# A change to a kernel

A Trainium2 kernel in Tile for eight cores. Each change is traced through the code before it is run; then its result is given, and at the end why.

## The inputs

From the reference program:

~~~python
D_MODEL = 1024
BATCH = 1
SEQ = 512
DEPTH = 1
CHUNK = 64
D_MIX = D_MODEL
D_A = D_MIX // 2
D_B = D_MIX - D_A
H_A = 8
DH_A = D_A // H_A
H_B = 8
DH_B = D_B // H_B
SGU_BLOCK = 128
Q_BLOCK = 128
D_FF = 2816
N_SUB = 3
OFF_Z_A = 0
OFF_Q = 2 * D_A
OFF_K = OFF_Q + D_B
OFF_V = OFF_K + D_B
OFF_F = OFF_V + D_B
N_IN = OFF_F + H_B
EPS = 1e-6
NEG_INF = -1e30
kernel_name = 'hybrid_sgu_fox_macaron_block'
_first_inputs = setup_float32
_narrow_inputs = setup_float32
_drawn_inputs = setup_float32
def setup_float32(seed: int = 0) -> dict:
    key = jax.random.key(0)
    ks = jax.random.split(key, 20)
    f32 = jnp.float32
    n = lambda k, shape, s: jax.random.normal(k, shape, f32) * s
    return {
        'x': n(ks[0], (BATCH, SEQ, D_MODEL), 1.0),
        'c': n(ks[1], (BATCH, D_MODEL), 1.0),
        'w_ada': n(ks[2], (DEPTH, D_MODEL, N_SUB * 3 * D_MODEL), 0.1 * D_MODEL ** -0.5),
        'b_ada': n(ks[3], (DEPTH, N_SUB * 3 * D_MODEL), 0.01),
        'norm_pre_g': 1.0 + n(ks[4], (DEPTH, N_SUB, D_MODEL), 0.02),
        'norm_post_g': 1.0 + n(ks[5], (DEPTH, N_SUB, D_MODEL), 0.02),
        'ffn_w_gate': n(ks[6], (DEPTH, 2, D_MODEL, D_FF), D_MODEL ** -0.5),
        'ffn_w_up': n(ks[7], (DEPTH, 2, D_MODEL, D_FF), D_MODEL ** -0.5),
        'ffn_w_down': n(ks[8], (DEPTH, 2, D_FF, D_MODEL), D_FF ** -0.5),
        'w_in': n(ks[9], (DEPTH, D_MODEL, N_IN), D_MODEL ** -0.5),
        'sgu_ln_g': 1.0 + n(ks[10], (DEPTH, D_A), 0.02),
        'sgu_ln_b': n(ks[11], (DEPTH, D_A), 0.02),
        'sgu_w': n(ks[12], (DEPTH, H_A, SGU_BLOCK, SGU_BLOCK), SGU_BLOCK ** -0.5),
        'sgu_b': 1.0 + n(ks[13], (DEPTH, H_A, SGU_BLOCK), 0.02),
        'fox_b_f': 2.0 + n(ks[14], (DEPTH, H_B), 0.5),
        'gnorm_a_g': 1.0 + n(ks[15], (DEPTH, D_A), 0.02),
        'gnorm_b_g': 1.0 + n(ks[16], (DEPTH, D_B), 0.02),
        'w_out': n(ks[17], (DEPTH, D_MIX, D_MODEL), D_MIX ** -0.5),
    }
def setup_float32(seed=0):
    import zlib
    import numpy as np
    out = dict(_first_inputs(seed))
    spreads = {}
    factors = {'norm_post_g': 2.973,
     'sgu_ln_g': 8.0,
     'sgu_ln_b': 8.0,
     'sgu_b': 7.465,
     'gnorm_a_g': 5.815,
     'gnorm_b_g': 5.674}
    for name, (base, spread) in spreads.items():
        noise = np.random.default_rng([zlib.crc32(name.encode()), seed]).standard_normal(out[name].shape)
        drawn = base * np.exp(spread * noise) if base else spread * noise
        out[name] = __import__('jax').numpy.asarray(drawn.astype(out[name].dtype))
    for name, factor in factors.items():
        out[name] = (out[name] * factor).astype(out[name].dtype)
    return out
def setup_float32(seed=0):
    out = dict(_narrow_inputs(seed))
    wider = {'sgu_ln_g': 6.95, 'sgu_ln_b': 6.8, 'sgu_b': 6.5, 'gnorm_a_g': 4.9, 'gnorm_b_g': 4.91}
    for name, times in wider.items():
        mean = out[name].mean()
        out[name] = (mean + times * (out[name] - mean)).astype(out[name].dtype)
    return out
def setup_float32(seed=0):
    import zlib
    import numpy as np
    out = dict(_drawn_inputs(seed))
    spreads = {}
    factors = {}
    for name, (base, spread) in spreads.items():
        noise = np.random.default_rng([zlib.crc32(name.encode()), seed]).standard_normal(out[name].shape)
        drawn = base * np.exp(spread * noise) if base else spread * noise
        out[name] = __import__('jax').numpy.asarray(drawn.astype(out[name].dtype))
    for name, factor in factors.items():
        out[name] = (out[name] * factor).astype(out[name].dtype)
    return out
def setup_inputs():
    return {k: jnp.asarray(v).astype(jnp.bfloat16) for k, v in setup_float32(0).items()}
~~~

## The kernel

This version passes the check below.

~~~python
from concourse import mybir, dve_ops
import concourse.bass as bass
AF = mybir.ActivationFunctionType
OP = mybir.AluOpType
AX = mybir.AxisListType
BF = mybir.dt.bfloat16
F32 = mybir.dt.float32
ALL = ("core_a", "core_b", "hbm")
GRP = [list(range(8))]
EPS = 1e-6
NCH = 2
CT = 512 // NCH
OWN = CT // 8
NT = CT // 128
FW = OWN * 8
INFO = mybir.DependencyInfo(mybir.DependencyClass.Sync, mybir.DependencyReason.DATA)
def input_shard_spec():
    return {
        "c": (None, ALL),
        "w_ada": (None, ALL, None),
        "ffn_w_gate": (None, None, None, ALL),
        "ffn_w_up": (None, None, None, ALL),
        "ffn_w_down": (None, None, ALL, None),
        "sgu_ln_g": (None, ALL),
        "sgu_ln_b": (None, ALL),
        "sgu_w": (None, ALL, None, None),
        "sgu_b": (None, ALL, None),
        "fox_b_f": (None, ALL),
    }
def kernel(tc, ins, outs):
    nc = tc.nc
    PE, ACT, DVE, POOL, SP = nc.tensor, nc.scalar, nc.vector, nc.gpsimd, nc.sync
    out = outs[0]
    from contextlib import ExitStack
    with ExitStack() as es:
        cp = es.enter_context(tc.sbuf_pool(name="const", bufs=1))
        wp = es.enter_context(tc.sbuf_pool(name="work", bufs=2))
        w1 = es.enter_context(tc.sbuf_pool(name="work1", bufs=1))
        ps_gu = es.enter_context(tc.psum_pool(name="psgu", bufs=3))
        ps_dn = es.enter_context(tc.psum_pool(name="psdn", bufs=2))
        ps_y = es.enter_context(tc.psum_pool(name="psy", bufs=1))
        ps_st = es.enter_context(tc.psum_pool(name="psst", bufs=1))
        ps_m = es.enter_context(tc.psum_pool(name="psm", bufs=1))
        def after(load, ins):
            tc.add_manual_dep(load.ins, ins.ins.name, INFO, reason="load order")
        ACT.preload_act_table_set("natural_log_exp_and_others")
        cT = cp.tile([128, 1], BF, name="cT")
        wada = cp.tile([128, 9216], BF, name="wada")
        vecn = cp.tile([128, 128], BF, name="vecn")
        xn = [cp.tile([128, 1024], BF, name=f"xn{t}") for t in range(4)]
        wg = [cp.tile([128, 8, 352], BF, name=f"wg{s}") for s in range(2)]
        wu = [cp.tile([128, 8, 352], BF, name=f"wu{s}") for s in range(2)]
        wd = [cp.tile([128, 3, 1024], BF, name=f"wd{s}") for s in range(2)]
        xo = cp.tile([8 * 8, 1024], BF, name="xo")
        FT = [(0, 128), (128, 128), (256, 96)]
        def load_x(t, e):
            return e.dma_start(out=xn[t][:], in_=ins["x"][0, t * 128:(t + 1) * 128, :])
        def load_gu(w, key, s, k0, k1, e):
            return e.dma_start(out=w[s][:, k0:k1, :], in_=ins[key][0, s, k0 * 128:k1 * 128, :].rearrange("(k p) f -> p k f", p=128))
        def load_d(s, part, e):
            if part == 0:
                return e.dma_start(out=wd[s][:, 0:2, :], in_=ins["ffn_w_down"][0, s, 0:256, :].rearrange("(k p) d -> p k d", p=128))
            return e.dma_start(out=wd[s][0:96, 2, :], in_=ins["ffn_w_down"][0, s, 256:352, :])
        ACT.dma_start(out=cT[:], in_=ins["c"][0, :].rearrange("(p o) -> p o", o=1))
        load_x(0, SP)
        load_x(1, SP)
        SP.dma_start(out=wada[:, 0:2048], in_=ins["w_ada"][0, :, 0:2048])
        ACT.dma_start(out=vecn[0:72, :], in_=ins["b_ada"][0, :].rearrange("(r c) -> r c", c=128))
        ACT.dma_start(out=vecn[72:96, :], in_=ins["norm_pre_g"][0].rearrange("s (r c) -> (s r) c", c=128))
        load_gu(wg, "ffn_w_gate", 0, 0, 4, SP)
        ident = cp.tile([128, 128], BF, name="ident")
        ones = cp.tile([1, 128], BF, name="ones")
        c10 = cp.tile([128, 128], BF, name="c10")
        blk = cp.tile([128, 128], BF, name="blk")
        maskn = cp.tile([128, 128], BF, name="maskn")
        tri = cp.tile([128, 128], F32, name="tri")
        onesf = cp.tile([128, 128], F32, name="onesf")
        epsf = cp.tile([128, 1], F32, name="epsf")
        POOL.memset(ident[:], 0.0)
        POOL.affine_select(ident[:], ident[:], [[-1, 128]], OP.not_equal, 1.0, base=0, channel_multiplier=1)
        POOL.memset(maskn[:], 0.0)
        POOL.affine_select(maskn[:], maskn[:], [[-1, 128]], OP.is_ge, -1e30, base=0, channel_multiplier=1)
        DVE.memset(onesf[:], 1.0)
        POOL.affine_select(tri[:], onesf[:], [[1, 128]], OP.is_ge, 0.0, base=0, channel_multiplier=-1)
        DVE.memset(ones[:], 1.0)
        DVE.memset(epsf[:], EPS)
        DVE.memset(c10[:], 2.0 ** -10)
        DVE.memset(blk[:], 0.0)
        DVE.memset(blk[0:64, 0:64], 2.0 ** -9)
        DVE.memset(blk[64:128, 64:128], 2.0 ** -9)
        def rsqrt(v, n, tag, scale=1.0):
            l = wp.tile([128, n], F32, name=f"rl{tag}")
            r = wp.tile([128, n], F32, name=f"rr{tag}")
            ACT.activation(l[:], v, AF.Ln, scale=scale, bias=epsf[:, 0:1])
            ACT.activation(r[:], l[:], AF.Exp, scale=-0.5)
            return r
        def sigmoid(o, x, scale=1.0):
            ACT.activation(o, x, AF.Exp, scale=-scale)
            ACT.activation(o, o, AF.Ln, bias=1.0)
            ACT.activation(o, o, AF.Exp, scale=-1.0)
        vecT = cp.tile([128, 128], F32, name="vecT")
        mods = cp.tile([128, 72], F32, name="mods")
        Ssc = [cp.tile([128, 8], F32, name=f"S{s}") for s in range(3)]
        Gsc = [cp.tile([128, 8], F32, name=f"G{s}") for s in range(3)]
        scb = cp.tile([128, 1], BF, name="scb")
        def ada(b0, b1, tag):
            n = b1 - b0
            mp = ps_m.tile([128, n], F32, name="m")
            for b in range(b0, b1):
                PE.matmul(mp[:, b - b0:b - b0 + 1], wada[:, b * 128:(b + 1) * 128], scb[:], start=True, stop=True)
            mine = cp.tile([128, n], F32, name=f"adam{tag}")
            allm = cp.tile([128, 8, n], F32, name=f"adaa{tag}")
            DVE.tensor_copy(mine[:], mp[:])
            with tc.collective(replica_groups=GRP, shared_outs=[allm[:]], sems=1, stream="a") as cc:
                k = cc.remote_dma_broadcast_einops(allm[:], mine[:], remote_sem=cc.sems[0], repeat="R p f -> S p R f")
                cc.wait_inc(cc.sems[0], k, acquire=[allm[:]])
            yield cc
            DVE.tensor_reduce(mods[:, b0:b1], allm[:].rearrange("p r f -> p f r"), AX.X, OP.add)
            DVE.tensor_add(mods[:, b0:b1], mods[:, b0:b1], vecT[:, b0:b1])
            yield
        def mod_scale(s):
            c0 = (s * 3 + 1) * 8
            DVE.scalar_tensor_tensor(Ssc[s][:], mods[:, c0:c0 + 8], 1.0, vecT[:, 72 + 8 * s:80 + 8 * s], OP.add, OP.mult)
        def mod_gate(s):
            c0 = (s * 3 + 2) * 8
            DVE.scalar_tensor_tensor(Gsc[s][:], mods[:, c0:c0 + 8], 1.0, vecT[:, 96 + 8 * s:104 + 8 * s], OP.add, OP.mult)
        def shift(s):
            return mods[:, s * 24:s * 24 + 8]
        th_c = cp.tile([128, 1], F32, name="th_c")
        sigmoid(th_c[:], cT[:])
        DVE.tensor_mul(scb[:], th_c[:], cT[:])
        hT0 = [cp.tile([128, 8, CT], BF, name=f"hT0_{ch}") for ch in range(NCH)]
        def xstat(ch):
            ssq = wp.tile([128, NT], F32, name="ssq")
            j0 = w1.tile([128, 1024], BF, name="junk0")
            j1 = w1.tile([128, 1024], BF, name="junk1")
            a, b = xn[ch * NT], xn[ch * NT + 1]
            ACT.activation(j0[:], a[:], AF.Square, accum_out=ssq[:, 0:1])
            DVE.custom_op(dve_ops.TENSOR_TENSOR_REDUCE, out=j1[:], in0=b[:], in1=b[:], s0=0.0, s1=1.0, accum_out=ssq[:, 1:2])
            r = rsqrt(ssq[:], NT, "x", 1.0 / 1024)
            ACT.activation(a[:], a[:], AF.Copy, scale=r[:, 0:1])
            DVE.tensor_scalar(b[:], b[:], r[:, 1:2], None, OP.mult)
        def xtrans(ch):
            tps = []
            for d4 in range(0, 8, 4):
                tp = ps_dn.tile([128, 4, CT], BF, name="dn")
                for t in range(NT):
                    for dd in range(4):
                        PE.transpose(tp[:, dd, t * 128:(t + 1) * 128], xn[ch * NT + t][:, (d4 + dd) * 128:(d4 + dd + 1) * 128], ident[:])
                tps.append(tp)
            return tps
        def xmod(ch, tps):
            for dt in range(8):
                src = tps[dt // 4][:, dt % 4, :]
                if dt % 2 == 0:
                    DVE.tensor_scalar(hT0[ch][:, dt, :], src, Ssc[0][:, dt:dt + 1], mods[:, dt:dt + 1], OP.mult, OP.add)
                else:
                    ACT.activation(hT0[ch][:, dt, :], src, AF.Identity, scale=Ssc[0][:, dt:dt + 1], bias=mods[:, dt:dt + 1])
        xstat(0)
        ga = ada(0, 16, "a")
        cca = next(ga)
        tps = xtrans(0)
        vps = ps_st.tile([128, 128], BF, name="st")
        PE.transpose(vps[:, 0:96], vecn[0:96, :], ident[0:96, 0:96])
        DVE.tensor_copy(vecT[:, 0:96], vps[:, 0:96])
        for l in (load_gu(wg, "ffn_w_gate", 0, 4, 8, SP), load_gu(wu, "ffn_w_up", 0, 0, 4, SP),
                  load_gu(wu, "ffn_w_up", 0, 4, 8, SP), load_x(2, SP), load_x(3, SP), load_d(0, 0, SP), load_d(0, 1, SP)):
            after(l, cca.last_trigger) if False else None
        next(ga)
        mod_scale(0)
        xmod(0, tps)
        vecm = cp.tile([32, 128], BF, name="vecm")
        SP.dma_start(out=vecm[0:24, :], in_=ins["norm_post_g"][0].rearrange("s (r c) -> (s r) c", c=128))
        SP.dma_start(out=vecm[24:32, 0:64], in_=ins["gnorm_b_g"][0, :].rearrange("(r c) -> r c", c=64))
        SP.dma_start(out=vecm[24:32, 64:128], in_=ins["gnorm_a_g"][0, :].rearrange("(r c) -> r c", c=64))
        pid = SP.partition_id()
        for ch in range(NCH):
            SP.dma_start(out=xo[ch * OWN:(ch + 1) * OWN, :], in_=ins["x"][0, bass.ds(pid * OWN + ch * CT, OWN), :])
        SP.dma_start(out=wada[:, 2048:5632], in_=ins["w_ada"][0, :, 2048:5632])
        SP.dma_start(out=wada[:, 5632:9216], in_=ins["w_ada"][0, :, 5632:9216])
        win = cp.tile([128, 8, 321], BF, name="win")
        wsn = cp.tile([128, 128], BF, name="wsn")
        lng = cp.tile([128, 64], BF, name="lng")
        lnb = cp.tile([128, 64], BF, name="lnb")
        sgub = cp.tile([1, 128], BF, name="sgub")
        bfb = cp.tile([128, 1], BF, name="bfb")
        wout = cp.tile([128, 8, 1024], BF, name="wout")
        wsT = cp.tile([128, 128], BF, name="wsT")
        def loads_mix(dep):
            wsrc = ins["w_in"][0]
            ls = []
            ls.append(SP.dma_start(out=win[:, :, 320:321], in_=wsrc[:, bass.ds(pid + 2560, 1)].rearrange("(k p) f -> p k f", p=128)))
            for j, off in ((3, 512), (4, 2048), (0, 1024), (1, 0), (2, 1536)):
                ls.append(SP.dma_start(out=win[:, :, j * 64:(j + 1) * 64], in_=wsrc[:, bass.ds(pid * 64 + off, 64)].rearrange("(k p) f -> p k f", p=128)))
            ls.append(SP.dma_start(out=wsn[:], in_=ins["sgu_w"][0, 0]))
            ls.append(SP.dma_start(out=lng[:], in_=ins["sgu_ln_g"][0:1, :].to_broadcast([128, 64])))
            ls.append(SP.dma_start(out=lnb[:], in_=ins["sgu_ln_b"][0:1, :].to_broadcast([128, 64])))
            ls.append(SP.dma_start(out=sgub[:], in_=ins["sgu_b"][0]))
            ls.append(SP.dma_start(out=bfb[:], in_=ins["fox_b_f"][0:1, :].to_broadcast([128, 1])))
            after(ls[0], dep)
        def loads_out(half, dep):
            for q in range(half * 4, half * 4 + 4, 2):
                for p0, r0 in ((64, 0), (0, 512)):
                    l = SP.dma_start(out=wout[p0:p0 + 64, q:q + 2, :], in_=ins["w_out"][0, r0 + q * 64:r0 + (q + 2) * 64, :].rearrange("(r c) d -> c r d", c=64))
                    after(l, dep)
        def loads_ffn2(which, dep):
            if which == 0:
                ls = [load_gu(wg, "ffn_w_gate", 1, 0, 4, SP), load_gu(wg, "ffn_w_gate", 1, 4, 8, SP)]
            elif which == 1:
                ls = [load_gu(wu, "ffn_w_up", 1, 0, 4, SP), load_gu(wu, "ffn_w_up", 1, 4, 8, SP)]
            else:
                ls = [load_d(1, 0, SP), load_d(1, 1, SP)]
            for l in ls:
                after(l, dep)
        def ffn(s, ch, rhs, gate_first=False):
            actT = wp.tile([128, 3, CT], BF, name="actT")
            gus = {}
            def mm(ft, j):
                f0, fm = FT[ft]
                if ft not in gus:
                    gus[ft] = ps_gu.tile([128, 2, CT], F32, name="gu")
                w = (wg, wu)[j][s]
                for k in range(8):
                    m = PE.matmul(gus[ft][0:fm, j, :], w[:, k, f0:f0 + fm], rhs(k), start=k == 0, stop=k == 7)
                return m
            def act(ft):
                fm = FT[ft][1]
                gu = gus[ft]
                th = wp.tile([128, CT], F32, name="th")
                gt = wp.tile([128, CT], F32, name="gt")
                sigmoid(th[0:fm, :], gu[0:fm, 0, :])
                DVE.tensor_mul(gt[0:fm, :], th[0:fm, :], gu[0:fm, 0, :])
                DVE.tensor_mul(actT[0:fm, ft, :], gt[0:fm, :], gu[0:fm, 1, :])
            if gate_first:
                for ft in range(3):
                    mm(ft, 0)
                for ft in range(3):
                    m = mm(ft, 1)
                    act(ft)
                    yield m
            else:
                for ft in range(3):
                    mm(ft, 0)
                    yield None
                    m = mm(ft, 1)
                    act(ft)
                    yield m
            part = wp.tile([128, 8, 8, OWN], BF, name="part")
            recv = wp.tile([128, 8, FW], BF, name="recv")
            for dp in range(4):
                dn = ps_dn.tile([128, 2, CT], F32, name="dn")
                for j in range(2):
                    dt = dp * 2 + j
                    for ft, (f0, fm) in enumerate(FT):
                        m = PE.matmul(dn[:, j, :], wd[s][0:fm, ft, dt * 128:(dt + 1) * 128], actT[0:fm, ft, :], start=ft == 0, stop=ft == 2)
                o = part[:, :, dp * 2:dp * 2 + 2, :].rearrange("p s t c -> p t s c")
                i = dn[:].rearrange("p t (s c) -> p t s c", c=OWN)
                if dp % 2 == 0:
                    e = ACT.activation(o, i, AF.Copy)
                else:
                    e = DVE.tensor_copy(o, i)
                if dp < 3:
                    yield m
            with tc.collective(replica_groups=GRP, shared_outs=[recv[:]], sems=1, stream=ch) as cc:
                k = cc.remote_dma_broadcast_einops(recv[:], part[:].rearrange("p s t c -> p s (t c)"), remote_sem=cc.sems[0], rearrange="R p S f -> S p R f")
                cc.wait_inc(cc.sems[0], k, acquire=[recv[:]])
            recvs[(s, ch)] = recv
            yield e
        recvs = {}
        def bc_tok(v8):
            return v8.unsqueeze(2).to_broadcast([128, 8, OWN])
        def bc_dt(r):
            return r.unsqueeze(1).to_broadcast([128, 8, OWN])
        def colsum(sq, lhs):
            st = ps_st.tile([128, OWN], F32, name="st")
            for dt in range(8):
                PE.matmul(st[:], lhs[:], sq[:, dt, :], start=dt == 0, stop=dt == 7)
            return st
        def reduce_recv(s, ch):
            y = ps_y.tile([128, 8, OWN], F32, name="y")
            for r in range(8):
                PE.matmul(y[:].rearrange("p t c -> p (t c)"), ident[:], recvs[(s, ch)][:, r, :], start=r == 0, stop=r == 7)
            return y
        xcur = {}
        hgs = {}
        def exchange(s, ch, y, cmat, half):
            x = xcur[(s, ch)]
            sq = wp.tile([128, 8, OWN], BF, name="sq")
            yG = wp.tile([128, 8, OWN], F32, name="yG")
            ACT.activation(sq[:], y[:], AF.Square)
            DVE.scalar_tensor_tensor(yG[:], y[:], half, bc_tok(Gsc[s][:]), OP.mult, OP.mult)
            yield
            st = colsum(sq, cmat)
            yield
            r = rsqrt(st[:], OWN, "n")
            t = wp.tile([128, 8, OWN], F32, name="yt")
            DVE.tensor_mul(t[:], yG[:], bc_dt(r[:]))
            if s == 2:
                xb = wp.tile([128, 8, OWN], BF, name="xb")
                DVE.tensor_add(xb[:], t[:], x[:])
                yield
                op_ = ps_m.tile([OWN, 1024], BF, name="m")
                for dt in range(8):
                    PE.transpose(op_[:, dt * 128:(dt + 1) * 128], xb[:, dt, :], ident[:])
                ob = w1.tile([OWN, 1024], BF, name="ob")
                ACT.activation(ob[:, 0:512], op_[:, 0:512], AF.Copy)
                DVE.tensor_copy(ob[:, 512:1024], op_[:, 512:1024])
                og = w1.tile([OWN, 8, 1024], BF, name="og")
                with tc.collective(replica_groups=GRP, shared_outs=[og[:]], sems=1, stream=ch) as cc:
                    k = cc.remote_dma_broadcast_einops(og[:], ob[:], remote_sem=cc.sems[0], repeat="R p f -> S p R f")
                    cc.wait_inc(cc.sems[0], k, acquire=[og[:]])
                SP.dma_start(out=out[0, ch * CT:(ch + 1) * CT, :].rearrange("(r c) d -> c r d", c=OWN), in_=og[:])
                yield
                return
            xnew = wp.tile([128, 8, OWN], F32, name=f"xnew{s % 2}")
            DVE.tensor_add(xnew[:], t[:], x[:])
            xcur[(s + 1, ch)] = xnew
            sq2 = wp.tile([128, 8, OWN], BF, name="sq")
            xS = wp.tile([128, 8, OWN], F32, name="xS")
            ACT.activation(sq2[:], xnew[:], AF.Square)
            DVE.tensor_mul(xS[:], xnew[:], bc_tok(Ssc[s + 1][:]))
            yield
            st = colsum(sq2, c10)
            yield
            r = rsqrt(st[:], OWN, "n")
            t = wp.tile([128, 8, OWN], F32, name="yt")
            DVE.tensor_mul(t[:], xS[:], bc_dt(r[:]))
            h = wp.tile([128, 8, OWN], BF, name="h")
            last = DVE.tensor_add(h[:], t[:], bc_tok(shift(s + 1)))
            hg = wp.tile([128, 8, FW], BF, name=f"hg{s}")
            with tc.collective(replica_groups=GRP, shared_outs=[hg[:]], sems=1, stream=ch) as cc:
                if s == 0:
                    k = cc.remote_dma_broadcast_einops(hg[:], h[:], remote_sem=cc.sems[0], repeat="R p t c -> S p t (R c)")
                else:
                    k = cc.remote_dma_broadcast_einops(hg[:], h[:].rearrange("p t c -> p (t c)"), remote_sem=cc.sems[0], repeat="R p f -> S p R f")
                cc.wait_inc(cc.sems[0], k, acquire=[hg[:]])
            hgs[(s + 1, ch)] = hg[:] if s == 0 else hg[:].rearrange("p r (t c) -> p r t c", c=OWN)
            yield last
        kT = cp.tile([64, 512], BF, name="kT")
        vat = cp.tile([128, 4, 64], BF, name="vat")
        ncb = cp.tile([128, 512], F32, name="ncb")
        lf = cp.tile([128, 4], F32, name="lf")
        ys = {}
        def gelu(x, shape, p0, p1, tag):
            sq = wp.tile(shape, F32, name=f"gs{tag}")
            z = wp.tile(shape, F32, name=f"gz{tag}")
            g = wp.tile(shape, F32, name=f"gg{tag}")
            ACT.activation(sq[p0:p1], x, AF.Square)
            DVE.tensor_scalar(sq[p0:p1], sq[p0:p1], 0.044715, 1.0, OP.mult, OP.add)
            DVE.tensor_mul(z[p0:p1], sq[p0:p1], x)
            sigmoid(z[p0:p1], z[p0:p1], 2 * 0.7978845608028654)
            DVE.tensor_mul(g[p0:p1], z[p0:p1], x)
            return g
        def mixer(ch):
            hg = hgs[(1, ch)]
            tb = ch * CT
            T0 = ch * NT
            nat = ps_m.tile([128, NT, 129], F32, name="m")
            for t in range(NT):
                for k in range(8):
                    PE.matmul(nat[:, t, :], hg[:, k, t * 128:(t + 1) * 128], win[:, k, 192:321], start=k == 0, stop=k == 7)
            qu = ps_gu.tile([128, CT], F32, name="gu")
            for k in range(8):
                PE.matmul(qu[:], win[:, k, 0:128], hg[:, k, :], start=k == 0, stop=k == 7)
            kp = ps_gu.tile([64, CT], F32, name="gu")
            for k in range(8):
                PE.matmul(kp[:], win[:, k, 128:192], hg[:, k, :], start=k == 0, stop=k == 7)
            fx = wp.tile([128, NT], F32, name="fx")
            ax = wp.tile([128, NT], F32, name="ax")
            DVE.tensor_scalar(fx[:], nat[:, :, 128], bfb[:, 0:1], None, OP.add)
            DVE.scalar_tensor_tensor(ax[:], fx[:], -1.0, fx[:], OP.mult, OP.max)
            ACT.activation(ax[:], ax[:], AF.Exp, scale=-1.0)
            ACT.activation(ax[:], ax[:], AF.Ln, bias=1.0)
            DVE.scalar_tensor_tensor(lf[:, T0:T0 + NT], fx[:], 0.0, ax[:], OP.min, OP.subtract)
            gv = gelu(nat[:, :, 0:64], [128, NT, 64], 0, 128, "v")
            DVE.tensor_copy(vat[:, T0:T0 + NT, :], nat[:, :, 64:128])
            vst = wp.tile([128, 2, NT], F32, name="vst")
            vsq = w1.tile([128, NT, 64], F32, name="vsq")
            DVE.tensor_reduce(vst[:, 0, :], gv[:], AX.X, OP.add)
            DVE.tensor_mul(vsq[:], gv[:], gv[:])
            DVE.tensor_reduce(vst[:, 1, :], vsq[:], AX.X, OP.add)
            vall = wp.tile([128, 8, 2 * NT], F32, name="vall")
            with tc.collective(replica_groups=GRP, shared_outs=[vall[:]], sems=1, stream=ch) as cc:
                k = cc.remote_dma_broadcast_einops(vall[:], vst[:].rearrange("p a b -> p (a b)"), remote_sem=cc.sems[0], repeat="R p f -> S p R f")
                cc.wait_inc(cc.sems[0], k, acquire=[vall[:]])
            yield
            cb = ps_dn.tile([128, NT, 128], F32, name="dn")
            for t in range(NT):
                for tt in range(t + 1):
                    PE.matmul(cb[:, t, :], lf[:, T0 + tt:T0 + tt + 1].to_broadcast([128, 128]), (tri if tt == t else onesf)[:], start=tt == 0, stop=tt == t)
            if ch == 0:
                DVE.tensor_scalar(ncb[:, 0:CT], cb[:].rearrange("p t i -> p (t i)"), -1.0, None, OP.mult)
            else:
                DVE.tensor_scalar(ncb[:, tb:tb + CT], cb[:].rearrange("p t i -> p (t i)"), -1.0, ncb[:, tb - 1:tb], OP.mult, OP.add)
            qT = wp.tile([64, CT], BF, name="qT")
            ACT.activation(qT[:], qu[0:64, :], AF.Copy, scale=0.125)
            DVE.tensor_copy(kT[:, tb:tb + CT], kp[:])
            gu_ = gelu(qu[64:128, :], [128, CT], 64, 128, "u")
            yield
            Y = wp.tile([128, CT], BF, name="Y")
            Ps = []
            for t in range(NT):
                T = T0 + t
                n = 128 * (T + 1)
                S = ps_dn.tile([128, 512], F32, name="dn")
                PE.matmul(S[:, 0:n], qT[:, t * 128:(t + 1) * 128], kT[:, 0:n], start=True, stop=False)
                PE.matmul(S[:, n - 128:n], ident[:], maskn[:], start=False, stop=True)
                Sx = wp.tile([128, 512], F32, name="Sx")
                mx = wp.tile([128, 1], F32, name="mx")
                rs = wp.tile([128, 1], F32, name="rs")
                DVE.custom_op(dve_ops.TENSOR_TENSOR_REDUCE_ADD_MAX, out=Sx[:, 0:n], in0=S[:, 0:n], in1=ncb[:, 0:n], s0=-3e38, s1=1.0, accum_out=mx[:])
                DVE.tensor_scalar(mx[:], mx[:], -1.0, None, OP.mult)
                P = wp.tile([128, 512], BF, name="P")
                ACT.activation(P[:, 0:n], Sx[:, 0:n], AF.Exp, bias=mx[:], accum_out=rs[:])
                Ps.append((P, rs))
            for t in range(NT):
                n = 128 * (T0 + t + 1)
                P, rs = Ps[t]
                DVE.reciprocal(rs[:], rs[:])
                DVE.tensor_scalar(P[:, 0:n], P[:, 0:n], rs[:], None, OP.mult)
            yield
            yb = ps_m.tile([64, CT], F32, name="m")
            PTs = []
            for t in range(NT):
                T = T0 + t
                P, rs = Ps[t]
                pt = ps_gu.tile([128, 4, 128], BF, name="gu")
                for b in range(T + 1):
                    PE.transpose(pt[:, b, :], P[:, b * 128:(b + 1) * 128], ident[:])
                PT = wp.tile([128, 4, 128], BF, name="PT")
                ACT.activation(PT[:, 0:T + 1, :], pt[:, 0:T + 1, :], AF.Copy)
                PTs.append(PT)
            for t in range(NT):
                T = T0 + t
                for b in range(T + 1):
                    PE.matmul(yb[:, t * 128:(t + 1) * 128], vat[:, b, :], PTs[t][:, b, :], start=b == 0, stop=b == T)
            DVE.tensor_copy(Y[0:64, :], yb[:])
            sv = wp.tile([128, 2, NT], F32, name="sv")
            DVE.tensor_reduce(sv[:].rearrange("p a b -> p (a b)"), vall[:].rearrange("p r f -> p f r"), AX.X, OP.add)
            mu = wp.tile([128, NT], F32, name="mu")
            m2 = wp.tile([128, NT], F32, name="m2")
            va = wp.tile([128, NT], F32, name="va")
            DVE.tensor_scalar(mu[:], sv[:, 0, :], 1.0 / 512, None, OP.mult)
            DVE.tensor_mul(m2[:], mu[:], mu[:])
            DVE.scalar_tensor_tensor(va[:], sv[:, 1, :], 1.0 / 512, m2[:], OP.mult, OP.subtract)
            DVE.tensor_scalar(va[:], va[:], 0.0, None, OP.max)
            rv = rsqrt(va[:], NT, "x")
            vl = w1.tile([128, NT, 64], F32, name="vl")
            vb = wp.tile([128, NT, 64], BF, name="vb")
            for t in range(NT):
                DVE.tensor_scalar(vl[:, t, :], gv[:, t, :], mu[:, t:t + 1], rv[:, t:t + 1], OP.subtract, OP.mult)
            DVE.tensor_mul(vl[:], vl[:], lng[:].unsqueeze(1).to_broadcast([128, NT, 64]))
            DVE.tensor_add(vb[:], vl[:], lnb[:].unsqueeze(1).to_broadcast([128, NT, 64]))
            gate = ps_dn.tile([128, NT, 128], F32, name="dn")
            for t in range(NT):
                PE.matmul(gate[64:128, t, :], vb[:, t, :], wsT[:], start=True, stop=False)
                PE.matmul(gate[64:128, t, :], ones[0:1, 0:64], sgub[:], start=False, stop=True)
            DVE.tensor_mul(Y[64:128, :], gu_[64:128], gate[64:128].rearrange("p t i -> p (t i)"))
            Yr = wp.tile([128, 8, OWN], BF, name="Yr")
            with tc.collective(replica_groups=GRP, shared_outs=[Yr[:]], sems=1, stream=ch) as cc:
                k = cc.remote_dma_broadcast_einops(Yr[:], Y[:].rearrange("p (s c) -> p s c", c=OWN), remote_sem=cc.sems[0], rearrange="R p S c -> S p R c")
                cc.wait_inc(cc.sems[0], k, acquire=[Yr[:]])
            yield
            sq = wp.tile([128, 8, OWN], BF, name="sq")
            yg = wp.tile([128, 8, OWN], F32, name="yG")
            ACT.activation(sq[:], Yr[:], AF.Square)
            st = colsum(sq, blk)
            DVE.tensor_mul(yg[:], Yr[:], bc_tok(gnT[:]))
            r = rsqrt(st[:], OWN, "n")
            yn = wp.tile([128, 8, OWN], BF, name="yn")
            DVE.tensor_mul(yn[:], yg[:], bc_dt(r[:]))
            yield
            y = ps_y.tile([128, 8, OWN], F32, name="y")
            for dt in range(8):
                for R in range(8):
                    PE.matmul(y[:, dt, :], wout[:, R, dt * 128:(dt + 1) * 128], yn[:, R, :], start=R == 0, stop=R == 7)
            ys[ch] = y
            yield
        def run(g, n=1):
            v = None
            for _ in range(n):
                v = next(g, None)
            return v
        gnT = cp.tile([128, 8], F32, name="gnT")
        f0 = ffn(0, 0, lambda k: hT0[0][:, k, :], gate_first=True)
        run(f0, 1)
        xstat(1)
        tps1 = xtrans(1)
        run(f0, 1)
        xmod(1, tps1)
        run(f0, 1)
        xop = ps_m.tile([128, 8, 64], BF, name="m")
        for dt in range(8):
            PE.transpose(xop[:, dt, :], xo[:, dt * 128:(dt + 1) * 128], ident[0:64, 0:64])
        for ch in range(NCH):
            x0 = cp.tile([128, 8, OWN], F32, name=f"x0_{ch}")
            DVE.tensor_copy(x0[:], xop[:, :, ch * OWN:(ch + 1) * OWN])
            xcur[(0, ch)] = x0
        vps2 = ps_st.tile([128, 32], BF, name="st")
        PE.transpose(vps2[:], vecm[:], ident[0:32, 0:32])
        DVE.tensor_copy(vecT[:, 96:120], vps2[:, 0:24])
        DVE.tensor_copy(gnT[:], vps2[:, 24:32])
        d0 = run(f0, 4)
        loads_mix(d0)
        gb = ada(16, 72, "b")
        run(gb)
        f1 = ffn(0, 1, lambda k: hT0[1][:, k, :])
        run(f1, 2)
        run(gb)
        mod_gate(0)
        mod_scale(1)
        run(f1, 1)
        y0 = reduce_recv(0, 0)
        e0 = exchange(0, 0, y0, c10, 0.5)
        run(e0)
        run(f1, 1)
        run(e0, 2)
        run(f1, 2)
        run(e0, 1)
        last = run(e0, 1)
        mod_gate(1)
        mod_scale(2)
        mod_gate(2)
        d1 = run(f1, 4)
        wps = ps_m.tile([128, 128], BF, name="m")
        PE.transpose(wps[:], wsn[:], ident[:])
        DVE.tensor_copy(wsT[:], wps[:])
        DVE.memset(wsT[64:128, 0:64], 0.0)
        loads_out(0, d1)
        loads_out(1, d1)
        m0 = mixer(0)
        run(m0, 2)
        y1 = reduce_recv(0, 1)
        e1 = exchange(0, 1, y1, c10, 0.5)
        run(e1, 1)
        run(m0, 1)
        run(e1, 1)
        run(m0, 1)
        run(e1, 2)
        last = run(e1, 1)
        loads_ffn2(0, last)
        loads_ffn2(1, last)
        loads_ffn2(2, last)
        run(m0, 2)
        e0 = exchange(1, 0, ys[0], c10, 1.0)
        run(e0, 1)
        m1 = mixer(1)
        run(m1, 1)
        run(e0, 1)
        run(m1, 1)
        run(e0, 2)
        run(m1, 1)
        run(e0, 2)
        run(m1, 1)
        f0 = ffn(1, 0, lambda k: hgs[(2, 0)][:, :, k, :])
        run(f0, 2)
        run(m1, 1)
        run(f0, 2)
        run(m1, 1)
        e1 = exchange(1, 1, ys[1], c10, 1.0)
        run(e1, 1)
        run(f0, 1)
        run(e1, 2)
        run(f0, 1)
        run(e1, 1)
        run(f0, 1)
        run(e1, 2)
        run(f0, 3)
        f1 = ffn(1, 1, lambda k: hgs[(2, 1)][:, :, k, :])
        run(f1, 3)
        y0 = reduce_recv(1, 0)
        e0 = exchange(2, 0, y0, c10, 0.5)
        run(e0, 1)
        run(f1, 1)
        run(e0, 2)
        run(f1, 2)
        run(e0, 2)
        run(f1, 4)
        y1 = reduce_recv(1, 1)
        e1 = exchange(2, 1, y1, c10, 0.5)
        run(e1, 6)
~~~

## The check

Each version is built for the chip and then run in the instruction-level simulator with its race detector on. The run must end, and the outputs must be finite and agree with the reference within bounds. A version can fail by a data race, a semaphore race, a deadlock, NaN or inf, wrong values, a read of memory that it has not written, or a refusal by the build. The simulator fills memory that was never written with NaN and refuses most reads of bytes that still belong to an earlier tile. Tile gives a tile its slot at its first write; tiles of one tag take their slots in the order in which the code first writes them, while other ready work may be reordered; a deadlock over slots is found when the kernel is built.

## Change 1, to the kernel above

~~~diff
--- before.py
+++ after.py
@@ -8,7 +8,7 @@
 ALL = ("core_a", "core_b", "hbm")
 GRP = [list(range(8))]
 EPS = 1e-6
-NCH = 2
+NCH = 4
 CT = 512 // NCH
 OWN = CT // 8
 NT = CT // 128
@@ -68,6 +68,7 @@
         ACT.dma_start(out=vecn[0:72, :], in_=ins["b_ada"][0, :].rearrange("(r c) -> r c", c=128))
         ACT.dma_start(out=vecn[72:96, :], in_=ins["norm_pre_g"][0].rearrange("s (r c) -> (s r) c", c=128))
         load_gu(wg, "ffn_w_gate", 0, 0, 4, SP)
+        load_gu(wg, "ffn_w_gate", 0, 4, 8, SP)
         ident = cp.tile([128, 128], BF, name="ident")
         ones = cp.tile([1, 128], BF, name="ones")
         c10 = cp.tile([128, 128], BF, name="c10")
@@ -110,11 +111,11 @@
                 PE.matmul(mp[:, b - b0:b - b0 + 1], wada[:, b * 128:(b + 1) * 128], scb[:], start=True, stop=True)
             mine = cp.tile([128, n], F32, name=f"adam{tag}")
             allm = cp.tile([128, 8, n], F32, name=f"adaa{tag}")
-            DVE.tensor_copy(mine[:], mp[:])
+            cpy = DVE.tensor_copy(mine[:], mp[:])
             with tc.collective(replica_groups=GRP, shared_outs=[allm[:]], sems=1, stream="a") as cc:
                 k = cc.remote_dma_broadcast_einops(allm[:], mine[:], remote_sem=cc.sems[0], repeat="R p f -> S p R f")
                 cc.wait_inc(cc.sems[0], k, acquire=[allm[:]])
-            yield cc
+            yield cpy
             DVE.tensor_reduce(mods[:, b0:b1], allm[:].rearrange("p r f -> p f r"), AX.X, OP.add)
             DVE.tensor_add(mods[:, b0:b1], mods[:, b0:b1], vecT[:, b0:b1])
             yield
@@ -130,54 +131,55 @@
         sigmoid(th_c[:], cT[:])
         DVE.tensor_mul(scb[:], th_c[:], cT[:])
         hT0 = [cp.tile([128, 8, CT], BF, name=f"hT0_{ch}") for ch in range(NCH)]
-        def xstat(ch):
-            ssq = wp.tile([128, NT], F32, name="ssq")
-            j0 = w1.tile([128, 1024], BF, name="junk0")
-            j1 = w1.tile([128, 1024], BF, name="junk1")
-            a, b = xn[ch * NT], xn[ch * NT + 1]
-            ACT.activation(j0[:], a[:], AF.Square, accum_out=ssq[:, 0:1])
-            DVE.custom_op(dve_ops.TENSOR_TENSOR_REDUCE, out=j1[:], in0=b[:], in1=b[:], s0=0.0, s1=1.0, accum_out=ssq[:, 1:2])
-            r = rsqrt(ssq[:], NT, "x", 1.0 / 1024)
-            ACT.activation(a[:], a[:], AF.Copy, scale=r[:, 0:1])
-            DVE.tensor_scalar(b[:], b[:], r[:, 1:2], None, OP.mult)
-        def xtrans(ch):
-            tps = []
-            for d4 in range(0, 8, 4):
-                tp = ps_dn.tile([128, 4, CT], BF, name="dn")
-                for t in range(NT):
-                    for dd in range(4):
-                        PE.transpose(tp[:, dd, t * 128:(t + 1) * 128], xn[ch * NT + t][:, (d4 + dd) * 128:(d4 + dd + 1) * 128], ident[:])
-                tps.append(tp)
-            return tps
-        def xmod(ch, tps):
+        def xstat(t):
+            ssq = wp.tile([128, 1], F32, name="ssq")
+            a = xn[t]
+            if t % 2 == 0:
+                j0 = w1.tile([128, 1024], BF, name="junk0")
+                ACT.activation(j0[:], a[:], AF.Square, accum_out=ssq[:])
+            else:
+                j1 = w1.tile([128, 1024], BF, name="junk1")
+                DVE.custom_op(dve_ops.TENSOR_TENSOR_REDUCE, out=j1[:], in0=a[:], in1=a[:], s0=0.0, s1=1.0, accum_out=ssq[:])
+            r = rsqrt(ssq[:], 1, "x", 1.0 / 1024)
+            DVE.tensor_scalar(a[:], a[:], r[:, 0:1], None, OP.mult)
+        def xtrans(t):
+            tp = ps_gu.tile([128, 8, 128], BF, name="gu")
             for dt in range(8):
-                src = tps[dt // 4][:, dt % 4, :]
+                PE.transpose(tp[:, dt, :], xn[t][:, dt * 128:(dt + 1) * 128], ident[:])
+            return tp
+        def xmod(t, tp):
+            ch, o = t // NT, (t % NT) * 128
+            for dt in range(8):
+                dst = hT0[ch][:, dt, o:o + 128]
                 if dt % 2 == 0:
-                    DVE.tensor_scalar(hT0[ch][:, dt, :], src, Ssc[0][:, dt:dt + 1], mods[:, dt:dt + 1], OP.mult, OP.add)
+                    DVE.tensor_scalar(dst, tp[:, dt, :], Ssc[0][:, dt:dt + 1], mods[:, dt:dt + 1], OP.mult, OP.add)
                 else:
-                    ACT.activation(hT0[ch][:, dt, :], src, AF.Identity, scale=Ssc[0][:, dt:dt + 1], bias=mods[:, dt:dt + 1])
+                    ACT.activation(dst, tp[:, dt, :], AF.Identity, scale=Ssc[0][:, dt:dt + 1], bias=mods[:, dt:dt + 1])
+        pid = SP.partition_id()
         xstat(0)
         ga = ada(0, 16, "a")
-        cca = next(ga)
-        tps = xtrans(0)
+        adam_a = next(ga)
         vps = ps_st.tile([128, 128], BF, name="st")
         PE.transpose(vps[:, 0:96], vecn[0:96, :], ident[0:96, 0:96])
         DVE.tensor_copy(vecT[:, 0:96], vps[:, 0:96])
-        for l in (load_gu(wg, "ffn_w_gate", 0, 4, 8, SP), load_gu(wu, "ffn_w_up", 0, 0, 4, SP),
-                  load_gu(wu, "ffn_w_up", 0, 4, 8, SP), load_x(2, SP), load_x(3, SP), load_d(0, 0, SP), load_d(0, 1, SP)):
-            after(l, cca.last_trigger) if False else None
+        tps = [xtrans(0)]
+        xstat(1)
+        tps.append(xtrans(1))
         next(ga)
         mod_scale(0)
-        xmod(0, tps)
+        xmod(0, tps[0])
+        xmod(1, tps[1])
         vecm = cp.tile([32, 128], BF, name="vecm")
-        SP.dma_start(out=vecm[0:24, :], in_=ins["norm_post_g"][0].rearrange("s (r c) -> (s r) c", c=128))
-        SP.dma_start(out=vecm[24:32, 0:64], in_=ins["gnorm_b_g"][0, :].rearrange("(r c) -> r c", c=64))
-        SP.dma_start(out=vecm[24:32, 64:128], in_=ins["gnorm_a_g"][0, :].rearrange("(r c) -> r c", c=64))
-        pid = SP.partition_id()
+        ls = [load_gu(wu, "ffn_w_up", 0, 0, 4, SP), load_gu(wu, "ffn_w_up", 0, 4, 8, SP), load_x(2, SP), load_x(3, SP),
+              load_d(0, 0, SP), load_d(0, 1, SP),
+              SP.dma_start(out=wada[:, 2048:5632], in_=ins["w_ada"][0, :, 2048:5632]),
+              SP.dma_start(out=vecm[0:24, :], in_=ins["norm_post_g"][0].rearrange("s (r c) -> (s r) c", c=128)),
+              SP.dma_start(out=vecm[24:32, 0:64], in_=ins["gnorm_b_g"][0, :].rearrange("(r c) -> r c", c=64)),
+              SP.dma_start(out=vecm[24:32, 64:128], in_=ins["gnorm_a_g"][0, :].rearrange("(r c) -> r c", c=64))]
         for ch in range(NCH):
-            SP.dma_start(out=xo[ch * OWN:(ch + 1) * OWN, :], in_=ins["x"][0, bass.ds(pid * OWN + ch * CT, OWN), :])
-        SP.dma_start(out=wada[:, 2048:5632], in_=ins["w_ada"][0, :, 2048:5632])
-        SP.dma_start(out=wada[:, 5632:9216], in_=ins["w_ada"][0, :, 5632:9216])
+            ls.append(SP.dma_start(out=xo[ch * OWN:(ch + 1) * OWN, :], in_=ins["x"][0, bass.ds(pid * OWN + ch * CT, OWN), :]))
+        for l in ls:
+            after(l, adam_a)
         win = cp.tile([128, 8, 321], BF, name="win")
         wsn = cp.tile([128, 128], BF, name="wsn")
         lng = cp.tile([128, 64], BF, name="lng")
@@ -476,106 +478,90 @@
                     PE.matmul(y[:, dt, :], wout[:, R, dt * 128:(dt + 1) * 128], yn[:, R, :], start=R == 0, stop=R == 7)
             ys[ch] = y
             yield
-        def run(g, n=1):
+        def run(g, n=99):
             v = None
             for _ in range(n):
-                v = next(g, None)
+                w = next(g, None)
+                if w is None:
+                    break
+                v = w
             return v
         gnT = cp.tile([128, 8], F32, name="gnT")
-        f0 = ffn(0, 0, lambda k: hT0[0][:, k, :], gate_first=True)
-        run(f0, 1)
-        xstat(1)
-        tps1 = xtrans(1)
-        run(f0, 1)
-        xmod(1, tps1)
-        run(f0, 1)
-        xop = ps_m.tile([128, 8, 64], BF, name="m")
-        for dt in range(8):
-            PE.transpose(xop[:, dt, :], xo[:, dt * 128:(dt + 1) * 128], ident[0:64, 0:64])
-        for ch in range(NCH):
-            x0 = cp.tile([128, 8, OWN], F32, name=f"x0_{ch}")
-            DVE.tensor_copy(x0[:], xop[:, :, ch * OWN:(ch + 1) * OWN])
-            xcur[(0, ch)] = x0
-        vps2 = ps_st.tile([128, 32], BF, name="st")
-        PE.transpose(vps2[:], vecm[:], ident[0:32, 0:32])
-        DVE.tensor_copy(vecT[:, 96:120], vps2[:, 0:24])
-        DVE.tensor_copy(gnT[:], vps2[:, 24:32])
-        d0 = run(f0, 4)
-        loads_mix(d0)
-        gb = ada(16, 72, "b")
-        run(gb)
-        f1 = ffn(0, 1, lambda k: hT0[1][:, k, :])
-        run(f1, 2)
-        run(gb)
+        def small_vecs():
+            xop = ps_m.tile([128, 8, 64], BF, name="m")
+            for dt in range(8):
+                PE.transpose(xop[:, dt, :], xo[:, dt * 128:(dt + 1) * 128], ident[0:64, 0:64])
+            for ch in range(NCH):
+                x0 = cp.tile([128, 8, OWN], F32, name=f"x0_{ch}")
+                DVE.tensor_copy(x0[:], xop[:, :, ch * OWN:(ch + 1) * OWN])
+                xcur[(0, ch)] = x0
+            vps2 = ps_st.tile([128, 32], BF, name="st")
+            PE.transpose(vps2[:], vecm[:], ident[0:32, 0:32])
+            DVE.tensor_copy(vecT[:, 96:120], vps2[:, 0:24])
+            DVE.tensor_copy(gnT[:], vps2[:, 24:32])
+        def all_of(g):
+            v = None
+            for w in g:
+                v = w or v
+            return v
+        def h0(ch):
+            return lambda k: hT0[ch][:, k, :]
+        def h2(ch):
+            return lambda k: hgs[(2, ch)][:, :, k, :]
+        a0 = all_of(ffn(0, 0, h0(0)))
+        wa = SP.dma_start(out=wada[:, 5632:9216], in_=ins["w_ada"][0, :, 5632:9216])
+        xstat(2)
+        tps = [xtrans(2)]
+        xstat(3)
+        tps.append(xtrans(3))
+        xmod(2, tps[0])
+        xmod(3, tps[1])
+        a1 = all_of(ffn(0, 1, h0(1)))
+        after(wa, a0)
+        loads_mix(a0)
+        small_vecs()
+        gb = ada(16, 44, "b")
+        run(gb, 1)
+        run(gb, 1)
         mod_gate(0)
         mod_scale(1)
-        run(f1, 1)
-        y0 = reduce_recv(0, 0)
-        e0 = exchange(0, 0, y0, c10, 0.5)
-        run(e0)
-        run(f1, 1)
-        run(e0, 2)
-        run(f1, 2)
-        run(e0, 1)
-        last = run(e0, 1)
-        mod_gate(1)
-        mod_scale(2)
-        mod_gate(2)
-        d1 = run(f1, 4)
+        def ex(s, ch):
+            y = reduce_recv(s // 2, ch) if s != 1 else ys[ch]
+            return all_of(exchange(s, ch, y, c10, 1.0 if s == 1 else 0.5))
+        ex(0, 0)
+        a2 = all_of(ffn(0, 2, h0(2)))
         wps = ps_m.tile([128, 128], BF, name="m")
         PE.transpose(wps[:], wsn[:], ident[:])
         DVE.tensor_copy(wsT[:], wps[:])
         DVE.memset(wsT[64:128, 0:64], 0.0)
-        loads_out(0, d1)
-        loads_out(1, d1)
-        m0 = mixer(0)
-        run(m0, 2)
-        y1 = reduce_recv(0, 1)
-        e1 = exchange(0, 1, y1, c10, 0.5)
-        run(e1, 1)
-        run(m0, 1)
-        run(e1, 1)
-        run(m0, 1)
-        run(e1, 2)
-        last = run(e1, 1)
-        loads_ffn2(0, last)
-        loads_ffn2(1, last)
-        loads_ffn2(2, last)
-        run(m0, 2)
-        e0 = exchange(1, 0, ys[0], c10, 1.0)
-        run(e0, 1)
-        m1 = mixer(1)
-        run(m1, 1)
-        run(e0, 1)
-        run(m1, 1)
-        run(e0, 2)
-        run(m1, 1)
-        run(e0, 2)
-        run(m1, 1)
-        f0 = ffn(1, 0, lambda k: hgs[(2, 0)][:, :, k, :])
-        run(f0, 2)
-        run(m1, 1)
-        run(f0, 2)
-        run(m1, 1)
-        e1 = exchange(1, 1, ys[1], c10, 1.0)
-        run(e1, 1)
-        run(f0, 1)
-        run(e1, 2)
-        run(f0, 1)
-        run(e1, 1)
-        run(f0, 1)
-        run(e1, 2)
-        run(f0, 3)
-        f1 = ffn(1, 1, lambda k: hgs[(2, 1)][:, :, k, :])
-        run(f1, 3)
-        y0 = reduce_recv(1, 0)
-        e0 = exchange(2, 0, y0, c10, 0.5)
-        run(e0, 1)
-        run(f1, 1)
-        run(e0, 2)
-        run(f1, 2)
-        run(e0, 2)
-        run(f1, 4)
-        y1 = reduce_recv(1, 1)
-        e1 = exchange(2, 1, y1, c10, 0.5)
-        run(e1, 6)
+        ex(0, 1)
+        loads_out(0, a2)
+        a3 = all_of(ffn(0, 3, h0(3)))
+        loads_out(1, a3)
+        gc = ada(44, 72, "c")
+        run(gc, 1)
+        m0 = all_of(mixer(0))
+        ex(0, 2)
+        run(gc, 1)
+        mod_gate(1)
+        mod_scale(2)
+        mod_gate(2)
+        m1 = all_of(mixer(1))
+        e = ex(0, 3)
+        loads_ffn2(0, e)
+        ex(1, 0)
+        all_of(mixer(2))
+        e = ex(1, 1)
+        loads_ffn2(1, e)
+        loads_ffn2(2, e)
+        all_of(ffn(1, 0, h2(0)))
+        all_of(mixer(3))
+        ex(1, 2)
+        all_of(ffn(1, 1, h2(1)))
+        ex(2, 0)
+        ex(1, 3)
+        all_of(ffn(1, 2, h2(2)))
+        ex(2, 1)
+        all_of(ffn(1, 3, h2(3)))
+        ex(2, 2)
+        ex(2, 3)
~~~

### Trace

1. Hunks, in order.
   - `NCH = 4` gives CT = 128, OWN = 16, NT = 1, FW = 128. All per-chunk tiles shrink and chunk indices run 0..3.
   - The second half of `wg[0]` is loaded early on SP.
   - `ada` yields its DVE copy instead of `cc`.
   - `xstat`/`xtrans`/`xmod` become per token tile. The transposes move from tag "dn" to tag "gu" ([128, 8, 128] BF, 2 KiB).
   - The prologue loads are now tied to `adam_a`.
   - `run` stops on None, and `all_of` drains a generator.
   - The end of the kernel is rewritten as undivided calls over four chunks. The ada part is split into (16, 44) and (44, 72). The pools and their `bufs` are untouched.

2. Shapes at NT = 1. `xmod(t)` gives `ch = t`, `o = 0`, so `hT0[ch][:, dt, 0:128]` is filled whole for t = 0, 1, 2 and 3. `xo` rows `ch*16:(ch+1)*16` cover 0..63, which matches its `8 * 8` partitions and `ident[0:64, 0:64]`. `xop[:, :, ch*16:...]` ends at 64. In `mixer(3)`, T = 3, n = 512 and `ncb[:, 383:384]` was written by mixer(2). The first trip (n = 128) and a middle trip (ch = 2, n = 384) stay inside `S` [128, 512]. Shapes agree.

3. PSUM size. Banks are 3 (gu) + 2 (dn) + 1 (y) + 1 (st) + 1 (m) = 8. The largest new tile is `tp` = 8*128*2 = 2048 bytes, one bank. `op_` is 1024*2 = 2048 bytes. No growth in banks.

4. Are all `mods` columns written before use? ada(0, 16) writes 0:16, for shift 0 and scale 0. ada(16, 44) reads `wada` columns 2048:5632 and writes 16:44. `mod_gate(0)` needs 16:24, `mod_scale(1)` needs 32:40 and `shift(1)` needs 24:32, so all are covered. ada(44, 72) reads 5632:9216, loaded by `wa`, and covers the rest before `mod_gate(1)` (40:48), `mod_scale(2)` (56:64) and `mod_gate(2)` (64:72). `vecT[:, 96:120]` comes from `small_vecs()`, called earlier. Closed.

5. Does the new `run` cut the ada generator short? The first `run(gb, 1)` receives `cpy`. The second resumes through the reduce and the add, then receives None from the bare `yield` and breaks. Both DVE operations have been emitted by then, so the early break loses nothing. `all_of` uses a plain for loop, so Nones inside `ffn` and `exchange` do not stop it.

6. Manual dependencies. `after(l, adam_a)` holds SP loads behind a DVE copy that needs only `wada[:, 0:2048]`, `cT` and `scb`, none of which is in `ls`. `after(wa, a0)` waits on the last evacuation of ffn(0, 0), whose inputs `wu[0]`, `wd[0]` and `hT0[0]` do not come through `wa`. No cycle there.

7. The "recv" tag, 2 slots. First writes in order begin (0,0), (0,1), (0,2), (0,3). The third needs (0,0) read, and `ex(0, 0)` precedes `ffn(0, 2)`. The fourth needs (0,1), and `ex(0, 1)` precedes `ffn(0, 3)`. Clean for these four.

8. "hg0", 2 slots. The third is written in `ex(0, 2)` and needs `hgs[(1, 0)]` read by `mixer(0)`, which comes before it. The fourth needs `mixer(1)`, also before. Clean.

9. The "y" tag in `ps_y` has `bufs=1`. Which tiles want it, in code order?
   - `ex(0, 0)`: written by `reduce_recv` and read at once by `exchange`.
   - `ex(0, 1)`: the same.
   - `mixer(0)`: `y = ps_y.tile([128, 8, OWN], F32, name="y")`, kept in `ys[0]`.
   - `ex(0, 2)`: `y = ps_y.tile([128, 8, OWN], F32, name="y")` in `reduce_recv`.
   - `mixer(1)`, then `ex(0, 3)`, and so on.

   The only readers of `ys[0]` are in `ex(1, 0)`: `ACT.activation(sq[:], y[:], AF.Square)` and `DVE.scalar_tensor_tensor(yG[:], y[:], ...)`. That call is traced after `ex(0, 2)`, `mixer(1)` and `ex(0, 3)`. The single slot therefore frees only when `ex(1, 0)` has read it.

10. Could reordering run those two reads ahead of `ex(0, 2)`? The Square writes a tile of tag "sq" (`wp`, 2 slots) and the other a tile of tag "yG". First writes within one tag follow code order. The "sq" tiles of `ex(0, 2)` precede that of `ex(1, 0)`, and the first of them is written by a Square of the `ex(0, 2)` y. The "yG" tile of `ex(0, 2)` likewise needs that y.
    The circle is: y of `ex(0, 2)` needs the slot of `ys[0]`; that slot needs sq and yG of `ex(1, 0)`; those come after sq and yG of `ex(0, 2)`; those need y of `ex(0, 2)`. No schedule breaks it.

11. Did the old order contain that? Before, `run(e1, 1)` read `y1` before `run(m0, 2)` wrote `ys[0]`, and `e0 = exchange(1, 0, ys[0], ...)` with `run(e0, 1)` came right after. The slot was free each time, so the circle is new.

12. A second place: `xnew = wp.tile(..., name=f"xnew{s % 2}")`, 2 slots. "xnew0" is written by `ex(0, 0)`, `ex(0, 1)` and then `ex(0, 2)`. The first is stored in `xcur[(1, 0)]` and last read by `DVE.tensor_add(xnew[:], t[:], x[:])` in `ex(1, 0)`. The third write in `ex(0, 2)` needs that read. Yet the `t` it uses is a "yt" tile that follows the second "yt" of `ex(0, 2)`, which is computed from `xS`, itself made from the waiting `xnew`. This is another closed circle: two chunks fit two slots, four do not.

13. The same pattern at s = 1: "xnew1" of `ex(1, 2)` is a third tile, written before `ex(2, 0)` reads the first. Later y tiles repeat step 9 too: `ys[1]` is held while `ex(0, 3)` wants the slot.

14. Remaining places. Streams now number five (0..3 and "a"); the printed lines do not show a limit, so nothing rests on this. `xstat` scales `a` in place on DVE with an fp32 [128, 1] scalar, a legal form. TensorE transposes read SBUF and write BF PSUM in full even runs, as the PSUM page of the Trainium skill asks of 2-byte transposes.

15. Weighing. Shapes, columns and loads hold up. The slot circles of steps 9 to 13 are certain on every schedule, and they are met when Tile assigns slots while the kernel is built, before any value exists. The forecast is a deadlock reported by the build, first at the single "y" bank held by `ys[0]` across `ex(0, 2)`.

Verdict before the run: it deadlocks (chance of passing: 3 in 100).

### Result

The version deadlocked.

~~~text
concourse.bass_interp.DeadlockException: Deadlock detected!
Tile y_1227 (needed by I-1228, InstMatmult from kernel.py::284) is waiting for a slot of tag 'y' (without tag= or offset=, a tile's tag is its name) of pool 'psy' (bufs=1); all of that tag's slots are held by y_1162.
If the tiles on a line above must be live at the same time, raise bufs= for their tag or give some of them another tag.
Core 0, ins I-1229, InstMatmult from kernel.py::284 deadlocked waiting for instruction I-1228, InstMatmult from kernel.py::284 to start in instruction I-1229
Core 0, ins I-1230, InstMatmult from kernel.py::284 deadlocked waiting for instruction I-1229, InstMatmult from kernel.py::284 to start in instruction I-1230
Core 0, ins I-1238, InstActivation from kernel.py::292 deadlocked waiting for instruction I-1235, InstMatmult from kernel.py::284 to complete in instruction I-1238
Core 0, ins I-1239, InstTensorScalarPtr from kernel.py::293 deadlocked waiting for instruction I-1238, InstActivation from kernel.py::292 to complete in instruction I-1239
Core 0, ins I-1239, InstTensorScalarPtr from kernel.py::293 deadlocked waiting for instruction I-1235, InstM
~~~

## Trying a fix

Steps 9 to 11 found this: y_1162 is `ys[0]`, and y_1227 is the y of `ex(0, 2)`, wanting the one slot of 'psy'. Steps 12 and 13 add "xnew0" and "xnew1". With every bank taken, `ys` needs SBUF copies and each xnew its own tile.

~~~diff
--- before.py
+++ after.py
@@ -315,5 +315,5 @@
                 yield
                 return
-            xnew = wp.tile([128, 8, OWN], F32, name=f"xnew{s % 2}")
+            xnew = cp.tile([128, 8, OWN], F32, name=f"xnew{s}_{ch}")
             DVE.tensor_add(xnew[:], t[:], x[:])
             xcur[(s + 1, ch)] = xnew
@@ -477,5 +477,7 @@
                 for R in range(8):
                     PE.matmul(y[:, dt, :], wout[:, R, dt * 128:(dt + 1) * 128], yn[:, R, :], start=R == 0, stop=R == 7)
-            ys[ch] = y
+            yc = cp.tile([128, 8, OWN], F32, name=f"yc_{ch}")
+            DVE.tensor_copy(yc[:], y[:])
+            ys[ch] = yc
             yield
         def run(g, n=99):
~~~

The copy is traced before the next y is written, so the bank frees in code order; eight separate xnew tiles never wait. The recv, hg0, hg1, gu, dn and m tiles are then also read before their slots are rewritten, so code order itself is a valid schedule. The additions cost 6 KiB per partition in SBUF, less the 2 KiB of old xnew slots, beside halved chunk tiles. A pass is likely; five streams and the untested NT = 1 path remain the risk. Chance of passing: 82 in 100.

The patched version passed the check.

The patched version passed; it was not run on a chip. The patch cures the fault for the check and keeps the four chunks and their call order, giving up only one added DVE copy per `mixer` and SBUF space. The cause's "`ys` needs SBUF copies" is false: four y tiles take 4 × 8 × 16 × 4 = 2048 bytes per partition, so slices of one bank could hold them. Neither hunk was tested alone.

## Why change 1 failed

The rule is that of the check: a tag's tiles are first written in code order, so the last readers of a tag's slots must not all be queued, through any tag, behind the tile that waits for a slot. `ps_y` has one slot and "xnew0" two. Before the change each y was read before the next was written, and two chunks fitted the two xnew slots. The copy moves the reader of `ps_y` to just after its matmuls.

On a chip. The build stops while the instructions are being ordered, so no program exists and nothing reaches a chip.

The trace in hindsight. The forecast was right, and for the reported cause. Steps 9 and 10 decided it.

Step 1 is false in "All per-chunk tiles shrink": `Sx`, `P`, `PT` and `S` keep [128, 512] or [128, 4, 128].

The second fault, in steps 12 and 13, is removed in the patched version, where each xnew has its own tag in `cp`; that it alone would stop the build was not run.

Step 14 left the stream limit open. The patched version keeps all five streams and passed, so they stay within any limit that the check applies.

To carry over. When a change raises the chunk count or moves calls past one another, list each tag's first writes in the new order. Check that the last reader of at least one tile holding a slot of that tag does not have to wait, through the order of a tag or through data, for the tile that waits for a slot.
